# A change to a kernel

A Trainium2 kernel in raw Bass. Each change is traced through the code before it is run; then its result is given, and at the end why.

## The inputs

From the reference program:

~~~python
D_MODEL = 1024
BATCH = 1
SEQ = 256
DEPTH = 2
CHUNK = 64
N_MIXERS = 3
ALPHA = (2.0 * DEPTH) ** 0.25
BETA = (8.0 * DEPTH) ** -0.25
LN_EPS = 1e-5
RMS_EPS = 1e-6
SC_WIDTH = 3
MLA_HEADS = 8
QK_NOPE = 128
QK_ROPE = 64
V_HEAD = 128
Q_LORA = 3 * D_MODEL // 8
KV_LORA = D_MODEL // 4
ROPE_THETA = 10000.0
Q_BLOCK = 128
CONF_WIDTH = 31
D_FF = 4 * D_MODEL
N_A = len(range(0, DEPTH, N_MIXERS))
N_B = len(range(1, DEPTH, N_MIXERS))
N_C = len(range(2, DEPTH, N_MIXERS))
DEPTH_2 = 1
LEFT_CHUNKS = 8
BAND = LEFT_CHUNKS + 1
EPS = 1e-5
D_FF_2 = 2816
SSD_HEADS = 16
SSD_HEAD_DIM = 64
SSD_INNER = SSD_HEADS * SSD_HEAD_DIM
SSD_GROUPS = 2
SSD_STATE = 128
CONV_WIDTH = 4
CONV_DIM = SSD_INNER + 2 * SSD_GROUPS * SSD_STATE
ATT_HEADS = 8
ATT_HEAD_DIM = 64
ATT_INNER = ATT_HEADS * ATT_HEAD_DIM
MAX_REL = 256
MIX_WIDTH = SSD_INNER + ATT_INNER
PROJ_DIM = SSD_INNER + CONV_DIM + SSD_HEADS + 3 * ATT_INNER
_drawn_inputs = setup_inputs
def setup_inputs(seed=0):
    out = dict(first_inputs(seed))
    for name, value in second_inputs(seed + 1).items():
        if name != "x":
            out[name + "_2"] = value
    return out
def setup_inputs(seed=0):
    import zlib
    import numpy as np
    out = dict(_drawn_inputs(seed))
    spreads = {}
    factors = {'mla_g_q': 8.0,
     'mla_g_kv': 8.0,
     'ffn1_norm_2': 5.394,
     'mix_norm_2': 2.936,
     'conv_b_2': 15.315,
     'ssd_norm_2': 27.529,
     'rel_bias_2': 26.563,
     'ffn2_norm_2': 23.028,
     'final_norm_2': 22.773,
     'd_skip_2': 46.108}
    for name, (base, spread) in spreads.items():
        noise = np.random.default_rng([zlib.crc32(name.encode()), seed]).standard_normal(out[name].shape)
        drawn = base * np.exp(spread * noise) if base else spread * noise
        out[name] = __import__('jax').numpy.asarray(drawn.astype(out[name].dtype))
    for name, factor in factors.items():
        out[name] = (out[name] * factor).astype(out[name].dtype)
    return out
~~~

## The kernel

This version passes the check below. Parts that the changes do not touch are left out, as marked.

~~~python
from contextlib import ExitStack
import numpy as np
import concourse.bass as bass
from concourse import mybir
F32 = mybir.dt.float32
F32R = mybir.dt.float32r
BF16 = mybir.dt.bfloat16
ACT = mybir.ActivationFunctionType
ALU = mybir.AluOpType
AX_X = mybir.AxisListType.X
P = 128
TOKENS = 256
TILES = TOKENS // P
D = 1024
KD = D // P
HALF = 512
# ... lines 17 to 29 left out
NOPE, ROPE, Q_LORA, KV_LORA = 128, 64, 384, 256
KQ, KKV = Q_LORA // P, KV_LORA // P
QK_SCALE = float(NOPE + ROPE) ** -0.5
# ... lines 33 to 39 left out
Z0, XBC0, DT0 = 0, SSD_INNER, SSD_INNER + XBC
Q0 = DT0 + SSD_HEADS
K0, V0 = Q0 + ATT_INNER, Q0 + 2 * ATT_INNER
MASKED = -1.0e30
HIDDEN = 1.0e30
SC_TAPS, XBC_TAPS = 3, 4
# ... lines 46 to 53 stand in the diff
    c[:, C_ID:C_ID + P] = np.eye(P)
# ... lines 55 to 67 stand in the diff
    SG_CHUNKS = D_FF_2 // CHUNK_F
    SC_CHUNKS = D // CHUNK_F
    N_SC = 4 * SC_CHUNKS
    N_FF = 2 * FF_CHUNKS
    N_MLA = 4 + 4 + 2 + 4
    N_SG = 3 * SG_CHUNKS
# ... lines 74 to 78 left out
    S_MLA = S_FF[0] + N_FF
# ... lines 80 to 86 left out
    DQ, KV, UQ, UK, UV, WO = S_MLA, S_MLA + 2, S_MLA + 4, S_MLA + 8, S_MLA + 9, S_MLA + 10
    UQ_COLS = 2 * (NOPE + ROPE)
    KV_COLS = KV_LORA + 2 * ROPE
# ... lines 90 to 93 left out
    for m in range(UQ, UQ + 4):
        width[m], loads[m] = KQ * UQ_COLS, 4
# ... lines 96 to 104 left out
    with ExitStack() as ctx:
# ... lines 106 to 116 left out
        hh = sb("hh", [P, 2 * CT, TOKENS], F32R)
        hl = sb("hl", [P, 2 * CT, TOKENS], F32R)
# ... lines 119 to 121 left out
        tmp_d = sb("tmp_d", [P, HALF])
# ... lines 123 to 125 left out
        cst = sb("cst", [P, C_ALL])
        rows = sb("rows", [ROWS, P])
# ... lines 128 to 134 left out
        rstd = sb("rstd", [P, 4])
        sumsq = sb("sumsq", [P, 4])
        half_neg = sb("half_neg", [P, 1])
        mean_sq = sb("mean_sq", [P, TILES, 2])
        rms_part = sb("rms_part", [P, 3])
        rms_dev = sb("rms_dev", [P, TILES])
        arena = sb("arena", [P, 10368])
        acc = ctx.enter_context(nc.psum_tensor("acc", [P, 4, HALF], F32))
        up_banks = ctx.enter_context(nc.psum_tensor("up", [P, 4, HALF], F32))
        up = [up_banks[:, i, :] for i in range(4)]
# ... lines 145 to 151 stand in the diff
        def take(n, *dims):
            a = arena[:, at[0]:at[0] + n]
            at[0] += n
            if len(dims) == 2:
                a = a.rearrange("p (a b) -> p a b", a=dims[0])
            return a
        q_nope = take(HEADS * TOKENS, HEADS, TOKENS)
        k_nope = take(HEADS * TOKENS, HEADS, TOKENS)
# ... lines 160 to 165 stand in the diff
        v_a = normed
        b_sum = (arena[:, 0:HALF], arena[:, HALF:2 * HALF])
        h_sum = arena[:, 2 * HALF:3 * HALF]
        latent_q = normed[:, 0, 0:2 * Q_LORA].rearrange("p (t n) -> p t n", t=TILES)
        latent_kv = normed[:, 1, 0:2 * KV_LORA].rearrange("p (t n) -> p t n", t=TILES)
        at[0] = 0
        bc_t = take(4 * TOKENS, 4, TOKENS)
        xs_t = take(8 * TOKENS, 8, TOKENS)
        hankel = xs_t
        q_b = take(4 * TOKENS, 4, TOKENS)
        k_b = take(4 * TOKENS, 4, TOKENS)
        v_b = take(TILES * HALF, TILES, HALF)
        xdt = take(TILES * D, TILES, D)
        xdt_end = take(D)
        cb_diag = take(4 * P, 4, P)
        cb_off = take(2 * P, 2, P)
        k_pads = (k_b, gain[:, :].rearrange("p (a b) -> p a b", a=4))
        prob_b = arena[:, 0:2 * 384].rearrange("p (a b) -> p a b", a=2)
        dt_work = take(10 * 32, 10, 32)
        a_row = take(SSD_HEADS)
        dtb_row = take(SSD_HEADS)
        dskip_row = take(SSD_HEADS)
# ... lines 188 to 200 left out
        hi_done, lo_done, slab_used = sem("hi_done"), sem("lo_done"), sem("slab_used")
        act_step, dve_step, pool_step = sem("act_step"), sem("dve_step"), sem("pool_step")
        cols_turned, pool_ready, rms_taken = sem("cols_turned"), sem("pool_ready"), sem("rms_taken")
        class Sems:
            def __init__(self, part, names):
                self.s = {n: sem(f"{part}_{n}") for n in names.split()}
            def __getitem__(self, n):
                return self.s[n]
        NORMS = 8
        norm = [Sems(f"norm{b}", "rows rstd tok" + " stat" * (b <= 4) + " resid squares" * (b >= 4)) if b else None for b in range(NORMS)]
        turned, operand_high, operand_low, acc_part, seeded = (
            sem("turned"), sem("operand_high"), sem("operand_low"), sem("acc_part"), sem("seeded"))
        fresh = Sems("fresh", "sum act hidden turned hi")
# ... lines 214 to 220 stand in the diff
                        "y_sum z_gate y_gated sumsq rstd y_n y_ps_t y_hi y_lo gate")
        def up_view(w):
            return w.rearrange("(k p) n -> p k n", p=P)
        def up_chunks(w):
            return w.rearrange("(k p) (c f) -> p k c f", p=P, f=CHUNK_F)
# ... lines 226 to 246 left out
        latent_parts = ((hh, hl), (hh, hl), (xh, xl))
        def rope_queries(h):
            return hh[:, h // 2, h % 2 * P:(h % 2 + 1) * P]
        rope_high = ((slice(0, ROPE), 0), (slice(ROPE, P), 1))
        late_queries = slice(P, TOKENS)
        rope_keys, rope_key_rest = hl[:, 0, :], (hl[:, 1, :], hl[:, 2, :])
# ... lines 253 to 260 left out
        def _(sp):
            def load(m, dst, src):
                sp.dma_start(dst, src).then_inc(landed[m % RING], 16)
# ... lines 264 to 266 left out
            sp.dma_start(cst[:, 0:C_TRI], consts[:, 0:C_TRI]).then_inc(ident_landed, 16)
# ... lines 268 to 401 left out
        def _(pool):
            steps = [0]
            def then(ins):
                steps[0] += 1
                ins.then_inc(pool_step, 1)
                pool.wait_ge(pool_step, steps[0])
            nc.gpsimd.memset(zeros[:, :], 0.0).then_inc(pool_ready, 1)
            then(nc.gpsimd.memset(mask_row[:, :], 0.0))
            nc.gpsimd.memset(mask_row[0:1, 0:ATTN_CHUNK], HIDDEN).then_inc(pool_ready, 1)
            nc.gpsimd.memset(mask_ones[:, :, :], 1.0).then_inc(pool_ready, 1)
            then(nc.gpsimd.memset(half_neg[:, :], -0.5))
            pool.wait_ge(pool_ready, 3)
            then(nc.gpsimd.memset(k_rot[ROPE:P, 0, :], 0.0))
            then(nc.gpsimd.memset(k_rot[0:ROPE, 1, :], 0.0))
            pool.sem_inc(pool_ready, 1)
            pool.wait_ge(landed[0], 16)
            pool.dma_start(cst[:, C_TRI:], consts[:, C_TRI:]).then_inc(const_landed, 16)
            pool.dma_start(rows[ROW_SC:ROW_XBC, :], t["sc_conv_w"][0].rearrange("k (f p) -> (k f) p", p=P))\
                .then_inc(const_landed, 16)
            pool.dma_start(rows[ROW_XBC:ROW_XBC_B, :], t["conv_w_2"][0].rearrange("k (f p) -> (k f) p", p=P))\
                .then_inc(const_landed, 16)
            pool.dma_start(rows[ROW_XBC_B:ROWS, :], t["conv_b_2"][0].rearrange("(f p) -> f p", p=P))\
                .then_inc(const_landed, 16)
            def norm_rows(b, *pairs):
                for dst, v, n in pairs:
                    pool.dma_start(dst, spread(v, n)).then_inc(norm[b]["rows"], 16)
            def root(dst, src, eps):
                n = dst.shape[-1]
                then(nc.gpsimd.tensor_scalar(dst, src, eps, None, ALU.add))
                return nc.gpsimd.tensor_tensor(dst, dst, half_neg[:, :].to_broadcast([P, n]), ALU.pow)
            def layer_norm_root(b, tiles=range(TILES)):
                for tile in tiles:
                    pool.wait_ge(norm[b]["stat"], tile + 1)
                    root(rstd[:, tile:tile + 1], mean_var[:, tile, 1:2], LN_EPS).then_inc(norm[b]["rstd"], 1)
# ... lines 436 to 440 left out
            layer_norm_root(2)
            pool.dma_start(g_q, spread(t["mla_g_q"][0], Q_LORA)).then_inc(mla["rows"], 16)
            pool.dma_start(g_kv, spread(t["mla_g_kv"][0], KV_LORA)).then_inc(mla["rows"], 16)
            pool.wait_ge(norm[2]["tok"], 2 * TILES)
            norm_rows(3, (gain[:, :], t["ln_mix_g"][1], D), (bias[:, :], t["ln_mix_b"][1], D))
# ... lines 446 to 451 stand in the diff
                      (gain2[:, :], t["ffn1_norm_2"][0], D))
            def rms_root(b, eps=RMS_EPS, tiles=range(TILES)):
                for tile in tiles:
                    r = rstd[:, 2 + tile:3 + tile]
                    pool.wait_ge(norm[b]["squares"], 2 * tile + 1)
                    then(nc.gpsimd.tensor_scalar(r, mean_sq[:, tile, 0:1], eps, None, ALU.add))
                    pool.wait_ge(norm[b]["squares"], 2 * tile + 2)
                    then(nc.gpsimd.tensor_tensor(r, r, mean_sq[:, tile, 1:2], ALU.add))
                    nc.gpsimd.tensor_tensor(r, r, half_neg[:, :], ALU.pow).then_inc(norm[b]["rstd"], 1)
# ... lines 461 to 463 left out
            pool.dma_start(gain2[:, :], spread(t["ssd_norm_2"][0], D)).then_inc(hy["rows"], 16)
            rms_root(5, 4.0 * RMS_EPS)
            pool.dma_start(a_row, spread(t["a_log_2"][0], SSD_HEADS)).then_inc(hy["rows"], 16)
            pool.dma_start(dtb_row, spread(t["dt_bias_2"][0], SSD_HEADS)).then_inc(hy["rows"], 16)
            pool.dma_start(dskip_row, spread(t["d_skip_2"][0], SSD_HEADS)).then_inc(hy["rows"], 16)
            pool.wait_ge(norm[5]["tok"], 2 * TILES)
            then(nc.gpsimd.memset(k_pads[0][ATT_HD:P, :, :], 0.0))
            nc.gpsimd.memset(k_pads[1][0:ATT_HD, :, :], 0.0).then_inc(pool_ready, 1)
            pool.wait_ge(hy["rows"], 64)
            pool.wait_ge(hy["cum_rows"], 1)
            pool.dma_start(cum_kept, rows[0:TILES * SSD_HEADS, :]).then_inc(hy["cum_kept"], 16)
            for g in range(4):
# ... lines 476 to 478 left out
                nc.gpsimd.tensor_tensor(y, y, per_head(dskip_row[:, 8 * h:8 * h + 8]), ALU.mult).then_inc(hy["y_skip"], 1)
# ... lines 480 to 495 left out
            for tile in range(TILES):
                pool.wait_ge(hy["sumsq"], tile + 1)
                root(rstd[:, tile:tile + 1], sumsq[:, 2 + tile:3 + tile], RMS_EPS).then_inc(hy["rstd"], 1)
# ... lines 499 to 502 left out
        def _(act):
            steps = [0]
            def then(ins):
                steps[0] += 1
                ins.then_inc(act_step, 1)
                act.wait_ge(act_step, steps[0])
            def copy(dst, src, **kw):
                return nc.scalar.activation(dst, src, ACT.Copy, **kw)
# ... lines 511 to 521 left out
            def operand_hi(b, tiles=range(TILES)):
                for tile in tiles:
                    for h in range(2):
                        g = 2 * tile + h
                        act.wait_ge(turned, 4 * b + g + 1)
# ... lines 527 to 535 left out
            def acc_squares(b, last, parts):
                for n in parts:
# ... lines 538 to 576 left out
            for c in range(SC_CHUNKS):
# ... lines 578 to 611 left out
                copy(hh[:, CT * (c % 2):CT * (c % 2) + CT, :],
                     tmp_d[:, :].rearrange("p (f n) -> p f n", f=CT)).then_inc(sc["y_hi"], 1)
# ... lines 614 to 621 left out
            def first_chunks(n, s, k, func, src_ready, factor):
# ... lines 623 to 633 left out
                for tile in range(TILES):
                    act.wait_ge(fresh["turned"], TILES * n + tile + 1)
# ... lines 636 to 640 left out
            def mlp_part(i, b):
# ... lines 642 to 668 left out
                hidden_hi(hh[:, 0:CT, :])
# ... lines 670 to 675 left out
            def glu_part(i, b):
# ... lines 677 to 681 left out
                def hidden_hi(dst):
                    copy(dst, pair(tmp_d[:, :])).then_inc(q["hidden_hi"], 1)
                def end_hidden_hi():
                    copy(end_hi, tmp_d[:, :].rearrange("p (k n) -> p k n", k=2 * CT)).then_inc(q["hidden_hi"], 1)
# ... lines 686 to 691 left out
                def chunk(off, c, j, rounded):
# ... lines 693 to 698 left out
                    hidden_hi(hh[:, CT * par:CT * par + CT, :])
# ... lines 700 to 719 left out
                hidden_hi(hh[:, CT:2 * CT, :])
# ... lines 721 to 739 left out
            def latent_hi(g, k, n):
                act.wait_ge(mla["turned"], g + 1)
                copy(latent_parts[g][0][:, k:k + n, :],
                     latent_bank[g][:, 0:n * TOKENS].rearrange("p (k n) -> p k n", k=n)).then_inc(mla["t_hi"], 1)
            act.wait_ge(slab_used, DQ + 2)
            for tile in range(TILES):
                nc.scalar.activation((tmp_a, tmp_b)[tile][:, 0:Q_LORA],
                                     acc[:, 2 * tile, 0:Q_LORA], ACT.Square, scale=float(Q_LORA) ** -0.5,
                                     accum_out=sumsq[:, tile:tile + 1]).then_inc(mla["sumsq"], 1)
            round_slab(DQ + RING)
            round_slab(DQ + 1 + RING)
            for tile in range(TILES):
# ... lines 752 to 758 stand in the diff
            act.wait_ge(slab_used, KV + 2)
            copy(pe_raw[:, 0, :], up[3][:, 0:TOKENS]).then_inc(mla["pe"], 1)
            round_slab(KV + RING)
# ... lines 762 to 771 stand in the diff
                    round_slab(UQ + j + RING)
            round_slab(UQ + 2 + RING)
            for j in range(4):
# ... lines 775 to 781 stand in the diff
                    .then_inc(mla["k_out"], 1)
            def attention(i, scale, maxima, prob, s_tile, t_bank, o_hi, o_tiles):
                q = att[i]
                def exps(h):
                    act.wait_ge(q["negmax"], maxima * (h + 1))
                    if h >= 2:
                        act.wait_ge(q["turned"], h - 1)
# ... lines 789 to 795 left out
                def turned_out(g):
                    act.wait_ge(q["turned"], g + 1)
# ... lines 798 to 800 left out
                def output(g):
                    act.wait_ge(q["o_ps"], g + 1)
                    dst, src = o_tiles(g)
                    copy(o_hi(dst), src).then_inc(q["o_hi"], 1)
                return exps, turned_out, output
            def rope_parts_hi():
                for half, i in rope_high:
                    copy(hh[half, :, i * P:(i + 1) * P], q_rot[half, :, late_queries]).then_inc(mla["t_hi"], 1)
                for half, i in rope_high:
                    copy(rope_keys[half], k_rot[half, i, :]).then_inc(mla["t_hi"], 1)
                for half, i in rope_high:
                    copy(rope_key_rest[1 - i][half], k_rot[half, 1 - i, :]).then_inc(mla["t_hi"], 1)
            exps_a, turned_a, output_a = attention(0, -1.0, 2, prob_a, lambda h: up[h % 2], up[2],
                                                   lambda d: xh[d[0], d[1], :], mla_out)
            for h in range(HEADS + 3):
# ... lines 816 to 823 left out
                if h == 1:
                    act.wait_ge(slab_used, UV + 1)
                    copy(v_a[:, 0, :].rearrange("p (h n) -> p h n", h=2), acc[:, 0:2, :]).then_inc(mla["values"], 1)
                if 2 <= h <= 5:
                    act.wait_ge(mla["values"], TILES)
# ... lines 829 to 870 left out
            act.wait_ge(hy["rows"], 64)
# ... lines 872 to 893 left out
            def keys_queries(j):
                act.wait_ge(slab_used, HQK + j + 1)
                part = slice(CT * (j % 2), CT * (j % 2) + CT)
                src = up[2 + j % 2][:, :].rearrange("p (f n) -> p f n", f=CT)
                if j < 2:
                    copy(q_b[:, part, :], src, scale=float(ATT_HD) ** -0.5).then_inc(hy["qk_out"], 1)
                else:
                    copy(k_pads[0][half_rows(0), part, :], src[half_rows(0)])
                    copy(k_pads[1][half_rows(1), part, :], src[half_rows(1)]).then_inc(hy["qk_out"], 1)
# ... lines 903 to 953 left out
            for tile in range(TILES):
                act.wait_ge(hy["y_gated"], 1 + tile)
                nc.scalar.activation(z_gate[tile][:, :], y_tok[:, tile, :], ACT.Square, scale=float(D) ** -0.5,
                                     accum_out=sumsq[:, 2 + tile:3 + tile]).then_inc(hy["sumsq"], 1)
# ... lines 958 to 979 left out
            act.wait_ge(norm[7]["rstd"], 2)
            copy(x_tok[:, 1, 0:HALF], x_tok[:, 1, 0:HALF], scale=rstd[:, 3:4]).then_inc(norm[7]["resid"], 1)
        @block.vector
        def _(dve):
            steps = [0]
            vec = nc.vector
            def then(ins):
                steps[0] += 1
                ins.then_inc(dve_step, 1)
                dve.wait_ge(dve_step, steps[0])
# ... lines 990 to 1021 left out
            def layer_norm(b, last, rows_landed, ready, behind_first=None, before_sum=None, behind_sum=None, roots=(1, 2)):
                for tile in range(TILES):
# ... lines 1024 to 1034 left out
                    dve.wait_ge(norm[b]["rows"], rows_landed)
# ... lines 1036 to 1040 left out
                    dve.wait_ge(norm[b]["rstd"], roots[tile])
                    for c in HALVES:
                        vec.scalar_tensor_tensor(x[:, c], x[:, c], rstd[:, tile:tile + 1], bias[:, c],
                                                 ALU.mult, ALU.add).then_inc(norm[b][ready], 1)
# ... lines 1045 to 1053 left out
            def rms_root(b, tile):
                dve.wait_ge(rms_taken, (TILES if b == 7 else 0) + tile + 1)
                vec.reciprocal(rstd[:, 2 + tile:3 + tile], rms_dev[:, tile:tile + 1]).then_inc(norm[b]["rstd"], 1)
            def rms_norm(b, row, roots, rows_landed, tiles=range(TILES), of_acc=False):
                for tile in tiles:
                    dve.wait_ge(norm[b]["rstd"], roots[tile])
                    dve.wait_ge(norm[b]["rows"], rows_landed)
                    if b == 5:
                        dve.wait_ge(norm[b]["resid"], 2 * tile + 2)
                    for h, c in enumerate(HALVES):
                        src = acc[:, 2 * tile + h, :] if of_acc else x_tok[:, tile, c]
                        vec.scalar_tensor_tensor(normed[:, tile, c], src, rstd[:, 2 + tile:3 + tile],
                                                 row[:, c], ALU.mult, ALU.mult).then_inc(norm[b]["tok"], 1)
# ... lines 1067 to 1078 left out
            for c in range(SC_CHUNKS):
# ... lines 1080 to 1085 left out
                if c:
                    part_sum(c, 2, h_sum)
                    dve.wait_ge(sc["summed"], 3 * c)
                    vec.tensor_tensor(tmp_b[:, :], h_sum, tmp_a[:, :], ALU.mult).then_inc(sc["ch_made"], 1)
                else:
                    dve.wait_ge(slab_used, m + 3)
                    dve.wait_ge(sc["copied"], 3)
                    vec.tensor_tensor(tmp_b[:, :], up[2][:, :], tmp_a[:, :], ALU.mult).then_inc(sc["ch_made"], 1)
# ... lines 1094 to 1102 left out
                vec.tensor_tensor(tmp_d[:, :], b_sum[c % 2], tmp_c[:, :], ALU.mult).then_inc(sc["y_made"], 1)
# ... lines 1104 to 1106 left out
                rest(hl[:, CT * (c % 2):CT * (c % 2) + CT, :], tmp_d[:, :].rearrange("p (f n) -> p f n", f=CT),
                     hh[:, CT * (c % 2):CT * (c % 2) + CT, :]).then_inc(sc["chunk"], 1)
# ... lines 1109 to 1123 left out
            def first_chunks(n, s, k, both, ready):
                split_slab(s + 2)
                for tile in range(TILES):
# ... lines 1127 to 1129 left out
                    vec.tensor_tensor((tmp_c, tmp_d)[tile][:, 0:k * P], a, b, ALU.mult).then_inc(fresh["hidden"], 1)
                    split_slab(s + 3 + tile)
                for tile in range(TILES):
                    dve.wait_ge(fresh["hi"], TILES * n + tile + 1)
                    rest(hl[:, 0:k, tile * P:(tile + 1) * P], up[2 + tile][:, 0:k * P].rearrange("p (f n) -> p f n", f=k),
                         hh[:, 0:k, tile * P:(tile + 1) * P]).then_inc(ready, 1)
                split_slab(s + 5)
            def mlp_part(i):
                s, q, before = S_FF[i], mlp, i * (FF_CHUNKS - 2)
                def squared(c, par):
# ... lines 1140 to 1142 left out
                    vec.scalar_tensor_tensor(tmp_c[:, :], tmp_b[:, :], 0.0, tmp_b[:, :], ALU.max, ALU.mult)\
# ... lines 1144 to 1168 left out
            def glu_part(i):
# ... lines 1170 to 1173 left out
                def gated(c):
                    dve.wait_ge(q["gate"], c)
                    dve.wait_ge(q["summed"], 2 * c)
                    vec.tensor_tensor(tmp_d[:, :], tmp_b[:, :], tmp_c[:, :], ALU.mult).then_inc(q["hidden"], 1)
# ... lines 1178 to 1180 left out
                def chunk(c, j, split):
# ... lines 1182 to 1187 left out
                    hidden_lo(par, tmp_d).then_inc(q["chunk"], 1)
# ... lines 1189 to 1205 left out
                end_rest(tmp_d).then_inc(q["chunk"], 1)
# ... lines 1207 to 1214 left out
            split_slab(S_MLA + 3)
            dve.wait_ge(mla["rows"], 32)
            dve.wait_ge(mla["rstd"], 1)
            for tile in range(TILES):
                vec.scalar_tensor_tensor(latent_q[:, tile, :], acc[:, 2 * tile, 0:Q_LORA], rstd[:, tile:tile + 1], g_q,
                                         ALU.mult, ALU.mult).then_inc(mla["latent"], 1)
# ... lines 1221 to 1231 stand in the diff
                high, low = latent_parts[g]
                dve.wait_ge(mla["t_hi"], g + 1)
                rest(low[:, k:k + n, :], latent_bank[g][:, 0:n * TOKENS].rearrange("p (k n) -> p k n", k=n),
                     high[:, k:k + n, :]).then_inc(mla["t_lo"], 1)
            latent_rest(0, 0, 2)
            latent_rest(1, 2, 1)
            for tile in range(TILES):
                dve.wait_ge(mla["rstd"], 2 + tile)
                vec.scalar_tensor_tensor(latent_kv[:, tile, :], acc[:, 2 * tile + 1, 0:KV_LORA],
                                         rstd[:, 2 + tile:3 + tile], g_kv, ALU.mult, ALU.mult)\
                    .then_inc(mla["latent"], 1)
            split_slab(KV + RING)
            split_slab(KV + 1 + RING)
            latent_rest(2, KQ, 2)
            rotate(0, [(k_rot[c, i, :], c) for i, c in enumerate((slice(0, ROPE), slice(ROPE, P)))])
            for j in range(4):
                if j < 2:
                    split_slab(UQ + j + RING)
                if j == 3:
                    split_slab(UQ + 2 + RING)
                rotate(j + 1, [(q_rot[:, j, :], slice(0, P))])
            split_slab(UQ + 3 + RING)
# ... lines 1254 to 1257 left out
            def biased(h, S):
                if h >= 2:
                    dve.wait_ge(att[1]["turned"], h - 1)
# ... lines 1261 to 1265 left out
                then(ins)
                vec.tensor_scalar(head_max[:, 1, h, :], head_max[:, 0, h, :], -1.0, None, ALU.mult)\
                    .then_inc(att[1]["negmax"], 1)
            def attention(i, prob, s_bank, row_max, o_part, o_lo, o_hi):
                q = att[i]
                def scaled(g):
                    dve.wait_ge(q["probs"], 2 * g + 2)
                    then(vec.reciprocal(head_sum[:, 1, g, :], head_sum[:, 0, g, :]))
                    for a, b, n in ((0, P, 0), (P, 384, 1)):
                        vec.tensor_scalar(prob[:, g % 2, a:b], prob[:, g % 2, a:b], head_sum[:, 1, g, n:n + 1], None,
                                          ALU.mult).then_inc(q["normed"], 1)
# ... lines 1277 to 1279 left out
                def output(g):
                    dve.wait_ge(q["o_hi"], g + 1)
                    dst, src = o_part(g)
                    rest(o_lo(dst), src, o_hi(dst)).then_inc(q["o_lo"], 1)
                return scaled, maxima, output
            def rope_parts_lo():
                for (half, i), (other, _) in zip(rope_high, rope_high[::-1]):
                    dve.wait_ge(mla["t_hi"], 4 + i)
                    rest(hh[other, :, i * P:(i + 1) * P], q_rot[half, :, late_queries], hh[half, :, i * P:(i + 1) * P])\
                        .then_inc(mla["t_lo"], 1)
                for half, i in rope_high:
                    dve.wait_ge(mla["t_hi"], 6 + i)
                    rest(rope_key_rest[i][half], k_rot[half, i, :], rope_keys[half]).then_inc(mla["t_lo"], 1)
            scaled_a, maxima_a, output_a = attention(0, prob_a, up[0:2], smallest, mla_out, lambda d: xl[d[0], d[1], :],
                                                     lambda d: xh[d[0], d[1], :])
            for h in range(HEADS + 3):
# ... lines 1296 to 1303 left out
                if h == 1:
                    rope_parts_lo()
                    dve.wait_ge(slab_used, UV + 1)
                    vec.tensor_copy(halves(v_a[:, 1, :]), acc[:, 2:4, :]).then_inc(mla["values"], 1)
# ... lines 1308 to 1339 left out
            dve.wait_ge(hy["rows"], 64)
# ... lines 1341 to 1362 left out
            vec.tensor_scalar(adt, minus_adt, -1.0, None, ALU.mult).then_inc(hy["adt"], 1)
# ... lines 1364 to 1386 left out
            def dt_rows(tile):
                for h in range(2):
# ... lines 1389 to 1391 left out
                    vec.tensor_tensor(heads(xdt[:, tile, h * HALF:(h + 1) * HALF]), heads(acc[:, g, :]),
                                      per_head(dt[:, hd:hd + 8]), ALU.mult).then_inc(hy["xdt"], 1)
# ... lines 1394 to 1396 left out
            vec.tensor_tensor(heads(xdt_end, SSD_HEADS), heads(xdt[:, 0, :], SSD_HEADS),
                              per_head(dt_work[:, 7, 0:SSD_HEADS], SSD_HEADS), ALU.mult).then_inc(hy["cb"], 1)
# ... lines 1399 to 1414 left out
            for g in range(SSD_GROUPS):
                y = y_tok[:, 1, g * HALF:(g + 1) * HALF]
                vec.tensor_tensor(y, y, (tmp_c, tmp_d)[g][:, :], ALU.add).then_inc(hy["y_sum"], 1)
# ... lines 1418 to 1426 left out
            for p in range(4):
# ... lines 1428 to 1442 left out
                for n in (2 * p, 2 * p + 1):
# ... lines 1444 to 1446 left out
                    vec.tensor_tensor(w, w, cb, ALU.mult).then_inc(hy["seg_w"], 1)
# ... lines 1448 to 1457 left out
            for tile in range(TILES):
# ... lines 1459 to 1461 left out
                vec.tensor_tensor(y, y, z_gate[tile][:, :], ALU.mult).then_inc(hy["y_gated"], 1)
                if tile == 0:
                    output_b(HEADS - 1)
            for tile in range(TILES):
                y = y_tok[:, tile, :]
                dve.wait_ge(hy["rstd"], tile + 1)
# ... lines 1468 to 1493 left out
            vec.tensor_tensor(x_tok[:, 1, HALVES[0]], acc[:, 2, :], gain[:, HALVES[0]], ALU.mult).then_inc(norm[7]["resid"], 1)
            rms_root(7, 1)
            dve.wait_ge(norm[7]["rstd"], 2)
# ... lines 1497 to 1499 left out
        def _(pe):
            mm = nc.tensor.matmul
            def weights(m, off=0):
                pe.wait_ge(lo_done, off + (m + 1))
            def up_block(dst, m, col, step, k_tiles, x_tile=0, w_tile=0, first=True, last=True, parts=(xh, xl)):
                high, low = parts
                for k in range(k_tiles):
                    c = (w_tile + k) * step + col
                    w_h = weight_hi[:, m % RING, c:c + P]
                    w_l = weight_lo[:, m % RING, c:c + P]
                    mm(dst, w_h, high[:, x_tile + k, :], start=first and k == 0, stop=False)
                    mm(dst, w_h, low[:, x_tile + k, :], start=False, stop=False)
                    ins = mm(dst, w_l, high[:, x_tile + k, :], start=False, stop=last and k == k_tiles - 1)
                return ins
# ... lines 1514 to 1600 left out
            def turn_tile(b, src, tile):
                if b == 0:
                    pe.wait_ge(x_landed[tile], 16)
                for h in range(2):
# ... lines 1605 to 1609 left out
                    ins.then_inc(turned, 1)
# ... lines 1611 to 1617 left out
            for c in range(SC_CHUNKS):
                if c == 0:
# ... lines 1620 to 1622 left out
                    nc.tensor.transpose(up[3][:, 0:ROWS], rows[:, :], ident[0:ROWS, 0:ROWS]).then_inc(cols_turned, 1)
# ... lines 1624 to 1671 left out
            def first_chunks(n, b, src, s, k, ready):
# ... lines 1673 to 1675 left out
                def turn_hidden():
                    for tile in range(TILES):
                        pe.wait_ge(fresh["hidden"], TILES * n + tile + 1)
                        for f in range(k):
                            c = slice(f * P, (f + 1) * P)
                            ins = nc.tensor.transpose(up[2 + tile][:, c], (tmp_c, tmp_d)[tile][:, c], ident)
                        ins.then_inc(fresh["turned"], 1)
# ... lines 1683 to 1687 left out
            def mlp_part(i, b, src, at, turn):
                s, q, before = S_FF[i], mlp, i * FF_CHUNKS
                first_chunks(i, b - 1, src, s, 4, (q["chunk"], before + 2))
# ... lines 1691 to 1705 left out
                last_products(b, CT, [(m + 2 + n, *rows, lambda c=before + FF_CHUNKS - 2 + n: pe.wait_ge(q["chunk"], c))
                                      for n, rows in enumerate((hidden(1), hidden(0), end_hidden()))], at, turn)
            def glu_part(i, b, src, at=None, turn=None):
                s, q, before, sums = S_SG[i], glu, i * (SG_CHUNKS + 1), 2 * i * (SG_CHUNKS - 1)
                first_chunks(2 + i, b - 1, src, s, CT, (q["chunk"], before + 2))
# ... lines 1711 to 1734 left out
                last_products(b, CT, [(m + 3 + n, *rows, lambda c=before + SG_CHUNKS - 1 + n: pe.wait_ge(q["chunk"], c))
                                      for n, rows in enumerate((hidden(0), hidden(1), end_hidden()))], at, turn)
# ... lines 1737 to 1751 left out
            def turn_latent(g):
                pe.wait_ge(mla["latent"], TILES if g < 2 else 2 * TILES)
                blocks = (((0, 0), (0, 1), (1, 0), (1, 1)), ((2, 0), (2, 1)), ((0, 0), (0, 1), (1, 0), (1, 1)))[g]
                src = latent_kv if g == 2 else latent_q
                for n, (k, tile) in enumerate(blocks):
                    ins = nc.tensor.transpose(latent_bank[g][:, n * P:(n + 1) * P], src[:, tile, k * P:(k + 1) * P], ident)
                ins.then_inc(mla["turned"], 1)
            for tile in range(TILES):
                for j in range(2):
                    weights(KV + j)
                    if tile and j:
# ... lines 1763 to 1789 stand in the diff
                if j < 2:
# ... lines 1791 to 1799 stand in the diff
                    if h >= 2:
                        pe.wait_ge(q[scores_read], per_head_read * (h - 1))
                    S = s_bank[h % 2]
                    score(h, 0, S[:, 0:P])
                    ins = score(h, 1, S[:, P:384])
                    (masks(S) if masks else ins).then_inc(q["scores"], 1)
                def turn_probs(g):
# ... lines 1807 to 1811 left out
                    ins.then_inc(q["turned"], 1)
                def outputs(g):
# ... lines 1814 to 1817 left out
                    mm(o, v(0, g), prob_t[:, g % 2, 0:TOKENS], start=True, stop=False, skip_group_check=True)
                    mm(o[:, P:TOKENS], v(1, g), prob_t[:, g % 2, TOKENS:384], start=False, stop=True,
# ... lines 1820 to 1824 left out
                        scores(g + 2)
                    if between:
                        between()
                    if g:
                        outputs(g - 1)
# ... lines 1830 to 1835 stand in the diff
                        pe.wait_ge(mla["t_hi"], 9)
                        pe.wait_ge(mla["t_lo"], 7)
                    mm(dst, rope_queries(h), rope_keys, start=False, stop=False, skip_group_check=True)
                    mm(dst, rope_queries(h), rope_key_rest[h % 2], start=False, stop=False, skip_group_check=True)
                else:
                    mm(dst, q_rot[:, h // 2, queries], k_rot[:, h % 2, keys], start=False, stop=False, skip_group_check=True)
            def mla_masks(S):
                ends = S.rearrange("p (t n) -> p t n", t=TILES)[:, :, P - ATTN_CHUNK:P]
                return mm(ends, mask_row[:, :], mask_ones[:, :, :], start=False, stop=True, skip_group_check=True)
            def latent_rows(c):
                return (lambda j, cut: xh[:, CT * c + j, cut]), (lambda j, cut: xl[:, CT * c + j, cut])
# ... lines 1847 to 1853 stand in the diff
            scores(0)
            scores(1)
            weights(UV)
            for k in range(KKV):
                for tile in range(TILES):
                    cut = slice(tile * P, (tile + 1) * P)
                    c = [slice(k * D + h * HALF, k * D + (h + 1) * HALF) for h in range(2)]
                    ins = token_block([acc[:, 2 * tile + h, :] for h in range(2)],
                                      xh[:, KQ + k, cut], xl[:, KQ + k, cut],
# ... lines 1863 to 1865 left out
            def values_ready():
                pe.wait_ge(mla["values"], TILES)
# ... lines 1868 to 1877 left out
            pe.wait_ge(mla["k_out"], 4)
            for g in range(HEADS + 1):
                if g == 1:
                    step(g, values_ready)
                elif g == 6:
                    step(g, first_rows)
                elif g == 8:
# ... lines 1885 to 1896 left out
            for j in range(6):
# ... lines 1898 to 1901 left out
                if j == 3:
                    pe.wait_ge(hy["adt"], 1)
                    pe.wait_ge(hy["v_out"], 2 * TILES)
                    mm(acc[0:TILES * SSD_HEADS, 2, P:2 * P], dt_work[:, 8, :], tri, start=True, stop=True)
                    mm(acc[:, 2, 32:32 + SSD_HEADS], after, adt_tile(0), start=True, stop=True)
                    mm(acc[:, 2, 32 + SSD_HEADS:64], tri, adt_tile(1), start=True, stop=True)
                    mm(acc[:, 2, 64:64 + SSD_HEADS], tri, adt_tile(0), start=True, stop=True).then_inc(hy["cum_ps"], 1)
# ... lines 1909 to 1928 left out
            for g in range(SSD_GROUPS):
                mm(up[g][:, 0:TOKENS], bc_t[:, g, 0:P], bc_t[:, 2 + g, :], start=True, stop=True)
                mm(up[g][:, TOKENS:384], bc_t[:, g, P:TOKENS], bc_t[:, 2 + g, P:TOKENS], start=True, stop=True)\
# ... lines 1932 to 1936 left out
            for g in range(SSD_GROUPS):
                mm(acc[:, g, :], cb_off[:, g, :], xdt_end[:, g * HALF:(g + 1) * HALF], start=True, stop=True)\
# ... lines 1939 to 2043 left out
~~~

## The check

Each version is built for the chip and then run in the instruction-level simulator with its race detector on. The run must end, and the outputs must be finite and agree with the reference within bounds. A version can fail by a data race, a semaphore race, a deadlock, NaN or inf, wrong values, a read of memory that it has not written, or a refusal by the build. The simulator fills memory that was never written with NaN and refuses most reads of bytes that still belong to an earlier tile.

## Change 1, to the kernel above

~~~diff
--- before.py
+++ after.py
@@ -46,8 +46,8 @@
 XT = XBC // P
 ROW_SC, ROW_XBC, ROW_XBC_B = 0, SC_TAPS * KD, SC_TAPS * KD + XBC_TAPS * XT
 ROWS = ROW_XBC_B + XT
-C_ID, C_TRI, C_AFTER, C_SWAP, C_COS, C_SIN = 0, 128, 256, 384, 512, 768
-C_ALL = 1024
+C_ID, C_TRI, C_AFTER, C_COS, C_SIN = 0, 128, 256, 384, 640
+C_ALL = 896
 def shape_constants():
     c = np.zeros((P, C_ALL), np.float32)
     i = np.arange(P)
@@ -55,13 +55,10 @@
     c[:, C_TRI:C_TRI + P] = i[:, None] <= i[None, :]
     c[:, C_AFTER:C_AFTER + P] = i[:, None] > i[None, :]
     h = ROPE // 2
-    for d in range(P):
-        src, sign = (d + h, -1.0) if d % ROPE < h else (d - h, 1.0)
-        c[src, C_SWAP + d] = sign
     inv = np.float32(10000.0) ** (-np.arange(0, ROPE, 2, dtype=np.float32) / np.float32(ROPE))
     ang = np.arange(TOKENS, dtype=np.float32)[None, :] * inv[i % h][:, None]
     c[:, C_COS:C_COS + TOKENS] = np.cos(ang)
-    c[:, C_SIN:C_SIN + TOKENS] = np.sin(ang)
+    c[:, C_SIN:C_SIN + TOKENS] = np.where(i[:, None] % ROPE < h, -1.0, 1.0) * np.sin(ang)
     return c
 def two_blocks(nc, t, consts, out):
     FF_CHUNKS = D_FF // CHUNK_F
@@ -145,7 +142,6 @@
         ident = cst[:, C_ID:C_ID + P]
         tri = cst[:, C_TRI:C_TRI + P]
         after = cst[:, C_AFTER:C_AFTER + P]
-        swap = cst[:, C_SWAP:C_SWAP + P]
         cos = cst[:, C_COS:C_COS + TOKENS]
         sin = cst[:, C_SIN:C_SIN + TOKENS]
         at = [0]
@@ -160,6 +156,7 @@
         q_rot = take(4 * TOKENS, 4, TOKENS)
         k_rot = take(2 * TOKENS, 2, TOKENS)
         pe_raw = take(2 * TOKENS, 2, TOKENS)
+        pe_partner = take(2 * TOKENS, 2, TOKENS)
         g_q = take(Q_LORA)
         g_kv = take(KV_LORA)
         prob_a = take(2 * 384, 2, 384)
@@ -214,7 +211,7 @@
         sc = Sems("sc", "copied summed ch_made conv0 y_made y_hi chunk")
         mlp = Sems("mlp", "small_out summed squared hidden_hi chunk")
         glu = Sems("glu", "small_out summed gate hidden hidden_hi chunk")
-        mla = Sems("mla", "rows latent_ps sumsq rstd latent turned t_hi t_lo pe q_out swapped rotated k_ps k_out values")
+        mla = Sems("mla", "rows product_ps sumsq rstd latent turned t_hi t_lo pe q_out swapped0 swapped1 rotated k_out values")
         att = [Sems(f"att{i}", "scores negmax probs normed turned t_out o_ps o_hi o_lo") for i in range(2)]
         hy = Sems("hy", "rows tap0 conv xbc dt_abs dt_exp adt qk_out v_out cum_ps cum_out cum_rows cum_kept cum_wide0 cum_wide1 decays "
                         "xs_ps xs_out y_skip xdt hank bias_ready cb_ps cb_act cb seg exp seg_w y_ps off_ps off_taken "
@@ -446,6 +443,14 @@
             for n, (c, k) in enumerate(((slice(0, 2), 2), (slice(2, 3), 3), (slice(3, 4), 4))):
                 pool.wait_ge(mla["sumsq"], k)
                 root(rstd[:, c], sumsq[:, c], MLA_EPS).then_inc(mla["rstd"], 1)
+            for r in range(5):
+                pool.wait_ge(mla["pe"], r + 1)
+                if r >= 2:
+                    pool.wait_ge(mla["rotated"], r)
+                for q in range(4):
+                    dst, src = 32 * q, 32 * (q ^ 1)
+                    pool.dma_start(pe_partner[dst:dst + 32, r % 2, :], pe_raw[src:src + 32, r % 2, :])\
+                        .then_inc(mla[f"swapped{r % 2}"], 16)
             layer_norm_root(3)
             pool.wait_ge(norm[3]["tok"], 2 * TILES)
             norm_rows(4, (gain[:, :], t["ln_ff_g"][1], D), (bias[:, :], t["ln_ff_b"][1], D),
@@ -752,7 +757,7 @@
                 if tile:
                     latent_hi(0, 0, 2)
                     latent_hi(1, 2, 1)
-                act.wait_ge(mla["latent_ps"], 1 + tile)
+                act.wait_ge(mla["product_ps"], 1 + tile)
                 nc.scalar.activation((tmp_c, tmp_d)[tile][:, 0:KV_LORA], acc[:, 2 * tile + 1, 0:KV_LORA], ACT.Square,
                                      scale=float(KV_LORA) ** -0.5, accum_out=sumsq[:, 2 + tile:3 + tile])\
                     .then_inc(mla["sumsq"], 1)
@@ -762,10 +767,11 @@
             round_slab(KV + 1 + RING)
             latent_hi(2, KQ, 2)
             for j in range(4):
-                act.wait_ge(slab_used, UQ + j + 1)
+                act.wait_ge(mla["product_ps"], TILES + j + 1)
                 if j:
                     act.wait_ge(mla["rotated"], j + 1)
                 copy(pe_raw[:, (j + 1) % 2, :], up[2 + j % 2][:, 0:TOKENS], scale=-QK_SCALE).then_inc(mla["pe"], 1)
+                act.wait_ge(slab_used, UQ + j + 1)
                 copy(q_nope[:, 2 * j:2 * j + 2, :], up[j % 2][:, :].rearrange("p (h n) -> p h n", h=2), scale=-QK_SCALE)\
                     .then_inc(mla["q_out"], 1)
                 if j < 2:
@@ -775,7 +781,7 @@
                 if j == 2:
                     round_slab(UQ + 3 + RING)
                 if j < 3:
-                    act.wait_ge(mla["k_ps"], j + 1)
+                    act.wait_ge(mla["product_ps"], TILES + 4 + j + 1)
                 else:
                     act.wait_ge(slab_used, UK + 1)
                 copy(k_nope[:, 2 * j:2 * j + 2, :], up[j][:, :].rearrange("p (h n) -> p h n", h=2))\
@@ -1221,11 +1227,11 @@
             split_slab(DQ + RING)
             split_slab(DQ + 1 + RING)
             def rotate(r, parts):
-                dve.wait_ge(mla["swapped"], r + 1)
+                dve.wait_ge(mla[f"swapped{r % 2}"], 64 * (r // 2 + 1))
                 if r >= 1:
                     dve.wait_ge(mla["rotated"], r + 1)
                 vec.tensor_tensor(tmp_c[:, 0:TOKENS], pe_raw[:, r % 2, :], cos, ALU.mult)
-                then(vec.tensor_tensor(tmp_d[:, 0:TOKENS], acc[:, 3, 0:TOKENS], sin, ALU.mult))
+                then(vec.tensor_tensor(tmp_d[:, 0:TOKENS], pe_partner[:, r % 2, :], sin, ALU.mult))
                 for dst, half in parts:
                     vec.tensor_tensor(dst, tmp_c[half, 0:TOKENS], tmp_d[half, 0:TOKENS], ALU.add).then_inc(mla["rotated"], 1)
             def latent_rest(g, k, n):
@@ -1763,27 +1769,21 @@
                         turn_latent(0)
                         turn_latent(1)
                     ins = key_latent(j, tile)
-                ins.then_inc(mla["latent_ps"], 1)
+                ins.then_inc(mla["product_ps"], 1)
             for j in range(2):
                 up_block(up[3][:, 0:TOKENS], KV + j, KV_LORA, KV_COLS, 4, 4 * j, 0, j == 0, j == 1)\
                     .then_inc(slab_used, 1)
-            def partner(r):
-                pe.wait_ge(mla["pe"], r + 1)
-                if r:
-                    pe.wait_ge(mla["rotated"], r + 1)
-                mm(acc[:, 3, 0:TOKENS], swap, pe_raw[:, r % 2, :], start=True, stop=True).then_inc(mla["swapped"], 1)
             pe.wait_ge(mla["t_lo"], 2)
             for j in range(4):
                 weights(UQ + j)
                 if j >= 2:
                     pe.wait_ge(mla["q_out"], j - 1)
+                up_block(up[2 + j % 2][:, 0:TOKENS], UQ + j, 2 * NOPE, UQ_COLS, KQ, parts=(hh, hl)).then_inc(mla["product_ps"], 1)
                 for f in range(2):
-                    up_block(up[j % 2][:, f * TOKENS:(f + 1) * TOKENS], UQ + j, f * NOPE, UQ_COLS, KQ, parts=(hh, hl))
-                up_block(up[2 + j % 2][:, 0:TOKENS], UQ + j, 2 * NOPE, UQ_COLS, KQ, parts=(hh, hl)).then_inc(slab_used, 1)
+                    ins = up_block(up[j % 2][:, f * TOKENS:(f + 1) * TOKENS], UQ + j, f * NOPE, UQ_COLS, KQ, parts=(hh, hl))
+                ins.then_inc(slab_used, 1)
                 if j == 0:
                     turn_latent(2)
-                if j < 3:
-                    partner(j)
             weights(UK)
             pe.wait_ge(mla["t_lo"], 3)
             for j in range(4):
@@ -1791,9 +1791,7 @@
                     pe.wait_ge(mla["q_out"], 3 + j)
                 for f in range(2):
                     ins = up_block(up[j][:, f * TOKENS:(f + 1) * TOKENS], UK, (2 * j + f) * NOPE, D, KKV, KQ)
-                ins.then_inc(mla["k_ps"] if j < 3 else slab_used, 1)
-                if j < 2:
-                    partner(3 + j)
+                ins.then_inc(mla["product_ps"] if j < 3 else slab_used, 1)
             def attention(i, score, scores_read, per_head_read, prob, v, s_bank, t_bank, o_dst, o_banks, own_banks=HEADS, masks=None):
                 q = att[i]
                 def scores(h):
@@ -1830,6 +1828,8 @@
                 return scores, step
             def mla_score(h, tile, dst):
                 queries, keys = slice(tile * P, (tile + 1) * P), slice(0, (tile + 1) * P)
+                if h >= 2 and h % 2 == 0 and tile == 0:
+                    pe.wait_ge(mla["rotated"], 3 + h // 2)
                 mm(dst, q_nope[:, h, queries], k_nope[:, h, keys], start=tile == 0, stop=False, skip_group_check=True)
                 if tile and h >= 2:
                     if h == 2:
@@ -1847,7 +1847,7 @@
             def heads_out(c):
                 pe.wait_ge(att[0]["o_lo"], CT * c + 2)
             pe.wait_ge(pool_ready, 4)
-            pe.wait_ge(mla["rotated"], 6)
+            pe.wait_ge(mla["rotated"], 3)
             pe.wait_ge(mla["k_out"], 2)
             scores, step = attention(0, mla_score, "probs", 2, prob_a, lambda kt, h: v_a[:, kt, h * P:(h + 1) * P], up[0:2], up[2],
                                      lambda h: mla_out(h)[1], 1, HEADS - 2, mla_masks)
~~~

### Trace

1. Hunks, in order.
   - Constants: `C_SWAP` goes. `C_COS, C_SIN` become 384 and 640, and `C_ALL` becomes 896.
   - `shape_constants`: the sign moves from the swap matrix into the sine columns.
   - Views: `swap` is removed.
   - Arena: `pe_partner`, 512 floats, is taken after `pe_raw`.
   - `mla` semaphores: `latent_ps` and `k_ps` become `product_ps`; `swapped` becomes `swapped0` and `swapped1`.
   - Pool: five rounds of four SBUF-to-SBUF DMAs.
   - ACT: three waits move to `product_ps`, and the `slab_used` wait moves below the `pe_raw` copy.
   - DVE: `rotate` reads `pe_partner` in place of `acc[:, 3]`.
   - PE: `partner` and its five calls go; the rope block of each UQ slab is issued first.
   - PE scores: the entry wait on `rotated` drops from 6 to 3, and `mla_score` gains a wait.

2. Does the arithmetic survive? The old matrix gave output d the value -x[d+32] for d % 64 < 32, and x[d-32] otherwise. The DMAs copy quarter `32 * (q ^ 1)` into quarter `32 * q`, which is the same pairing, and the new sine carries -1 on d % 64 < 32. The value `pe_raw*cos + partner*sin` is unchanged. The views 384..640 and 640..896 fill `C_ALL` exactly.

3. Does the arena hold? 2048 + 2048 + 1024 + 512 + 512 reach 6144. `pe_partner` ends at 6656, `g_q` at 7040, `g_kv` at 7296 and `prob_a` at 8064, under 10368. In the later layout 6144..8192 is `xdt`, so the shifted tiles stay inside the range that `xdt` already overlaid.

4. Pool rounds.
   - r=0 waits `pe` >= 1 and adds 4*16 = 64 to `swapped0`.
   - r=1 waits `pe` >= 2 and adds 64 to `swapped1`.
   - r=2 waits `pe` >= 3 and `rotated` >= 2, and reuses slot 0. `rotate(0)` gives two increments, so slot 0 has been read.
   - r=4 waits `rotated` >= 4, which is `rotate(2)`.
   
   DVE waits for 64, 128 and 192 on `swapped0`, and for 64 and 128 on `swapped1`. The Trainium skill's DMA page says only the full count means that the data landed, and that DMAs in flight sharing a semaphore can fill each other's count. Here each wait is for the total of everything issued so far on that semaphore, and r=2 cannot start before DVE has passed 64. This holds.

5. Is `pe_raw` overwritten too early? ACT at j=1 writes slot 0 after `rotated` >= 2. That follows `rotate(0)`, which itself followed all 64 of `swapped0`, so both the DVE and the DMA reads are finished. j=2 uses 3 and j=3 uses 4, in the same way.

6. `product_ps` counts: two from the KV latents, four from the UQ rope blocks (3..6), then three from UK (7..9). ACT waits `1 + tile`, `TILES + j + 1` = 3..6, and `TILES + 4 + j + 1` = 7..9. All match, and one engine makes every increment. For a cycle: Pool r=1 needs `pe` 2, ACT needs `product_ps` 3, and PE issues that block without needing Pool's loop. The UQ reuse waits on `q_out` do not depend on `rotate(4)`. No deadlock shows.

7. Score waits. Heads 0 and 1 need both key parts and `q_rot[:, 0]`, so `rotated` 3. For h=2, 4 and 6 the new wait is 4, 5 and 6, matching `q_rot[:, h // 2]`. This closes by `pe.wait_ge(mla["rotated"], 3 + h // 2)`, placed before the first matmul of that head.

8. Removing `partner` also removed its waits: `pe.wait_ge(mla["pe"], r + 1)` and the `rotated` wait. What else did they protect? `partner(0)` stood at the end of j=0, so PE passed `pe` >= 1 before starting j=1. That increment belongs to ACT's `copy(pe_raw[:, 0, :], up[3][:, 0:TOKENS])`, which is the read of bank `up[3]`.

9. Follow `up[3]`. PE fills it in the KV loop, `up_block(up[3][:, 0:TOKENS], KV + j, ...)`, ending with `slab_used` KV+2. ACT waits for that count and then copies it. The next write is at j=1: `up_block(up[2 + j % 2][:, 0:TOKENS], UQ + j, ...)` targets `up[3]` with start=True on the same columns. Which PE wait follows that ACT read?
   - `pe.wait_ge(mla["t_lo"], 2)`: from `latent_rest(1, ...)`, which needs `t_hi` 2. ACT makes that in the tile-1 branch before its Square, ahead of the copy.
   - `turn_latent(2)` after j=0: `latent` >= 4. DVE makes it after `rstd` 3, and Pool after `sumsq` 4, which is ACT's second KV Square. That Square precedes the copy on ACT, so it says nothing about the copy's completion.
   - `if j >= 2: pe.wait_ge(mla["q_out"], j - 1)`: not taken at j=1.
   - `weights(UQ + 1)`: `lo_done` >= UQ + 2, examined next.

10. Which ACT rounding feeds slab UQ+1? The line defining RING is left out. However, DVE issues `split_slab(S_MLA + 3)`, then only the latent work, then `split_slab(DQ + RING)` with DQ = S_MLA. Slabs split once each in sequence give RING = 4. Then UQ+1 = S_MLA+5 = DQ+1+RING. ACT's `round_slab(DQ + 1 + RING)` stands before the tile loop of Squares, and so before the `up[3]` copy. DVE's split of it stands before `latent_kv`. This wait therefore does not cover the read either.

11. Could queue order help? PE and ACT are separate queues. PE can reach j=1 as soon as Pool, DVE and the weights allow, while ACT's copy is still queued or running after its own `slab_used` wait. In time the copy probably runs early, because PE has three UQ blocks and a latent turn first. But no semaphore path leads from the copy's completion to the j=1 matmul. The PSUM page says two engines on one bank and quadrant must be guarded by semaphore, and that the hardware does not arbitrate.

12. Other banks, for the same loss.
    - j=2 writes `up[2]` after `q_out` >= 1. ACT increments it behind its j=0 rope copy, and the Trainium skill calls ScalarE's queue strict FIFO.
    - j=3 writes `up[3]` after `q_out` >= 2, likewise.
    - UK's `up[0]` and `up[1]` follow `q_out` 3 and 4, and by then `up[2]` and `up[3]` are covered.
    - `acc[:, 3]` before the UV products: PE has passed `t_lo` 3, which follows the `latent_kv` reads.
    
    Only j=1 is exposed.

13. `rope_parts_hi` reads every `q_rot` block, and PE's early `rotated` 6 no longer stands in front of the scores. ACT's calling lines are left out. `exps` waits on `negmax`, which DVE makes behind `rotate(4)`, so no fault is shown.

14. Weighing. The new DMA traffic, counts, space and arithmetic hold. The fault that remains is the lost `pe` >= 1 ordering. PE's j=1 rope block overwrites `up[3]` with nothing ordering it after ACT's read of the key rope rows. A race detector should report this even where timing would leave the values right. The doubt is the left-out RING, inferred as 4; with 3, `weights(UQ + 1)` would have covered the read. The forecast is a data race on that PSUM bank.

Verdict before the run: it fails with a data race (chance of passing: 13 in 100).

### Result

The version failed with a data race.

~~~text
PsumBankConflict: PSUM bank conflict (core 0): PE WRITE(up) and the earlier Activation READ(up) both use PSUM bank 7, partitions 0-31, and nothing orders them: the earlier instruction is Activation instruction #138 and engine PE is only synchronized with Activation instructions through #137.
Prior Instruction I-1032 : ACT Activation wait:S[slab_used]>=52 out=[dt.float32@arena_set+5632:[[10368, 128], [1, 256]]] in=[dt.float32@up_set+1536:[[2048, 128], [1, 256]], 0, 1, 0] func=ActivationFunctionType.Copy  update:S[mla_pe]++1
Current Instruction I-4595 :  PE Matmult wait:S[lo_done]>=54 out=[dt.float32@up_set+1536:[[2048, 128], [1, 256]]] in=[dt.float32r@hh_set:[[1024, 128], [1, 256]], dt.float32r@weight_hi_set+2304:[[8192, 128], [1, 128]]] start_tensor_calc=True stop_tensor_calc=False tile_size=(128, 128) tile_position=(0, 0) 
~~~

## Trying a fix

Step 9 found this fault. Bank 7 is `up[3]` (offset 1536); Activation #138 is `copy(pe_raw[:, 0, :], up[3][:, 0:TOKENS])`, waiting `slab_used` >= 52 (KV + 2). PE's `lo_done` >= 54 is `weights(UQ + 1)`, so j=1 must also wait for `pe` 1.

~~~diff
--- before.py
+++ after.py
@@ -1777,4 +1777,6 @@
             for j in range(4):
                 weights(UQ + j)
+                if j == 1:
+                    pe.wait_ge(mla["pe"], 1)
                 if j >= 2:
                     pe.wait_ge(mla["q_out"], j - 1)
~~~

The first `pe` increment completes the read of `up[3]`, so the j=1 rope block is ordered after it. That copy needs only the finished KV products, so no cycle appears, and later increments come from the same queue. Steps 4, 6, 7 and 12 leave the remaining orders and counts intact. The left-out lines, mainly the call of `rope_parts_hi` and the definition of `latent_bank`, are the remaining risk. Chance of passing: 85 in 100.

The patched version passed the check.

The pass confirms that the wait for `pe` 1 orders the `up[3]` reuse; no run was on a chip. The patch cures the fault with the one missing edge, gives up only the forbidden overlap, and keeps the DMAs. No other printed place needs mending. "needs only the finished KV products" is false: on ACT's queue the copy also stands behind both KV Squares and `round_slab(DQ + 1 + RING)`. The conclusion stands, because none of these needs PE's j=1 block. The forecast's closing risk concerned left-out lines.

## Why change 1 failed

The deciding rule is the PSUM page's: two engines on one bank and quadrant must be ordered by semaphore. Before the change, `partner(0)` at the end of j=0 executed `pe.wait_ge(mla["pe"], r + 1)`, which held PE back from j=1.

On a chip nothing orders the pair either. An overlap raises `PSUM_COLLISION` and corrupts the read, and an earlier write would corrupt the key rope rows. Ordinary timing probably hides both (not run).

The trace in hindsight. The forecast was right, by the right cause. Steps 8 to 10 decided it, and they hold: the lost wait, the bank pair, and the check that neither `t_lo`, `latent` nor `lo_done` covers the copy.

Step 10 inferred RING = 4 without its defining line. The message settles it: `weight_hi_set+2304` is 2048 + 256 in a row of 8192, slot 1 of 4, and 53 % 4 = 1. Step 14's doubt about 3 falls away.

Step 13 rested partly on ACT's left-out calling lines, and step 12 did not see which bank `latent_bank` uses. The patched version's pass shows no other fault there under the checker.

To carry over. When a change deletes an engine's waits, list every earlier access those waits also ordered, and check that something else still orders each one that needs it. Here a wait for the swap's input was also the only guard on reuse of the PSUM bank that input was copied from.
